# A change to a kernel

A Trainium2 kernel in raw Bass. Each change is traced through the code before it is run; then its result is given, and at the end why.

## The inputs

From the reference program:

~~~python
D_MODEL = 1024
BATCH = 1
SEQ = 256
DEPTH = 2
N_META = 16
GRID_W = 64
GLA_HEADS = 4
GLA_DK = 64
GLA_DV = 128
GLA_KEY = GLA_HEADS * GLA_DK
GLA_VAL = GLA_HEADS * GLA_DV
GLA_RANK = 16
GLA_TAU = 16.0
CHUNK = 64
ATT_HEADS = 8
ATT_KV_HEADS = 2
HEAD_DIM = 64
ATT_Q = ATT_HEADS * HEAD_DIM
ATT_KV = ATT_KV_HEADS * HEAD_DIM
Q_BLOCK = 128
ROPE_THETA = 10000.0
D_FF = 2816
EPS = 1e-6
IN_SIZES = (GLA_KEY, GLA_KEY, GLA_VAL, GLA_VAL, GLA_RANK, GLA_RANK,
            ATT_Q, ATT_KV, ATT_KV, D_MODEL, D_MODEL)
D_IN = sum(IN_SIZES)
SPLIT_POINTS = tuple(int(s) for s in np.cumsum(IN_SIZES)[:-1])
N_MIXERS = 2
N_CONV_LAYERS = (DEPTH + N_MIXERS - 1) // N_MIXERS
N_ATTN_LAYERS = DEPTH // N_MIXERS
CONV_WIDTH = 3
N_HEADS = 16
KV_LATENT = 128
N_IDX_HEADS = 8
IDX_DIM = 64
TOPK_MAX = 256
ATTN_IN_WIDTH = N_HEADS * KV_LATENT + KV_LATENT + N_IDX_HEADS * IDX_DIM + IDX_DIM + N_IDX_HEADS
N_BUCKETS = 32
MAX_DISTANCE = 128
N_GROUPS = 8
EXPERTS_PER_GROUP = 8
LN_EPS = 1e-5
def setup_inputs(seed=0):
    out = dict(first_inputs(seed))
    for name, value in second_inputs(seed + 1).items():
        if name != "x":
            out[name + "_2"] = value
    return out
def setup_inputs(seed=0):
    import zlib
    import numpy as np
    out = dict(_drawn_inputs(seed))
    spreads = {}
    factors = {'gla_gn': 3.408,
     'q_norm': 8.0,
     'k_norm': 8.0,
     'b_merge': 7.234,
     'kv_norm_g_2': 8.0,
     'kidx_ln_g_2': 6.977,
     'kidx_ln_b_2': 8.0,
     'router_bg_2': 8.0,
     'router_be_2': 8.0}
    for name, (base, spread) in spreads.items():
        noise = np.random.default_rng([zlib.crc32(name.encode()), seed]).standard_normal(out[name].shape)
        drawn = base * np.exp(spread * noise) if base else spread * noise
        out[name] = __import__('jax').numpy.asarray(drawn.astype(out[name].dtype))
    for name, factor in factors.items():
        out[name] = (out[name] * factor).astype(out[name].dtype)
    return out
~~~

## The kernel

This version passes the check below. Parts that the changes do not touch are left out, as marked.

~~~python
from contextlib import ExitStack
import numpy as np
import concourse.bass as bass
from concourse import mybir
ALU = mybir.AluOpType
ACT = mybir.ActivationFunctionType
AX = mybir.AxisListType
F32 = mybir.dt.float32
F32R = mybir.dt.float32r
I32 = mybir.dt.int32
P = 128
D = 1024
KD = D // P
SEQ, META = 256, 16
T = SEQ + META
TILES = [(0, 128), (128, 128), (256, 16)]
FF = 2816
NF = FF // P
# ... lines 19 to 29 left out
MORE = 16
NBLK = NE + MORE
GROUP = 4
NG0, NG = NE // GROUP, NBLK // GROUP
# ... lines 34 to 39 stand in the diff
    def __init__(self):
        self.at, self.n = {}, 0
    def add(self, name, n):
        self.at[name] = (self.n, n)
        self.n += n
    def __call__(self, buf, name, rows=P):
        a, n = self.at[name]
        return buf[0:rows, a:a + n]
def const_layout():
    c = Layout()
    for name, n in (("mean_d", 128), ("eps_rms", 1), ("eps_ln", 1), ("ident", 128), ("ones", 128), ("mean128", 128),
                    ("mean64", 128), ("swap", 128), ("before", 128), ("sum4", 32), ("low", 64), ("high", 64),
                    ("cos", T), ("sin", T), ("cosq", T), ("sinq", T), ("restart", T),
                    ("causal", 512), ("future", 512), ("onehot", 384), ("rev8", 8), ("steps8", 8), ("iota", 128),
                    ("row32", 1), ("one", 64), ("blocks", MORE), ("first", NE), ("late", NE), ("groups", 4)):
# ... lines 55 to 124 left out
        self.w13, self.w2, self.sel, self.g_full, self.xg, self.up, self.hs, self.t = w13, w2, sel, g_full, xg, up, hs, t
        self.sg, self.ht, self.y, self.ys, self.put, self.added, self.ps, self.ss = sg, ht, y, ys, put, added, ps, ss
class Steps:
    def __init__(self, eng, own):
        self.eng, self.own, self.sent, self.seen, self.last = eng, own, {}, {}, None
    def done(self, ins, sem=None):
        sem = sem or self.own
        self.sent[sem] = self.sent.get(sem, 0) + 1
        ins.then_inc(sem, 1)
        self.last = (sem, self.sent[sem])
    def settle(self):
        self.eng.wait_ge(*self.last)
    def need(self, sem, k=1):
        self.seen[sem] = self.seen.get(sem, 0) + k
        self.eng.wait_ge(sem, self.seen[sem])
def weight_plan(w):
    plan = []
    def rows(src, a=None, b=None):
        v = src.rearrange("(k p) n -> p k n", p=P)
        return v if a is None else v[:, :, a:b]
# ... lines 145 to 154 left out
    def ffn(l, j):
        for g in range(NF // 2):
            def up(buf, g=g):
# ... lines 158 to 175 left out
        def query(buf, wi=wi):
# ... lines 177 to 184 left out
        def by_pair(buf, src=w["w_pb"][l]):
# ... lines 186 to 202 left out
    for c in range(4):
        def view(buf, c=c):
            v = buf[:, :].rearrange("p (k n) -> p k n", k=NH2)
            return [(v, rows(w["attn_w_out_2"][0], 256 * c, 256 * c + 256))]
        plan.append((("d_out", c), view))
    plan.append((("moe", 1), None))
    return plan
def chunk_plan(plan):
    chunks = []
    def add(label, view, k, cols):
# ... lines 213 to 219 stand in the diff
                        "p (m k n) -> p m k n", m=2, k=KD)[:, m, :, ft * P:(ft + 1) * P], KD, P)
        elif kind == "down":
            for dt in range(2):
                add(label, lambda buf, dt=dt: buf[:, 0:11 * 256].rearrange(
                    "p (k n) -> p k n", k=11)[:, :, dt * P:(dt + 1) * P], 11, P)
        elif kind == "conv":
            for q in (1, 2, 0):
                add(label, lambda buf, q=q: buf[:, 0:KD * 384].rearrange(
                    "p (k n) -> p k n", k=KD)[:, :, q * P:(q + 1) * P], KD, P)
        elif kind == "pa":
            for x in (("pb", label[1]), label):
                for kk in range(4):
                    add(x, lambda buf, kk=kk: buf[:, 0:SLOT].rearrange(
                        "p (k n) -> p k n", k=4)[:, :, kk * 2 * P:(kk + 1) * 2 * P], 4, 2 * P)
        elif kind in ("out", "convout", "d_q"):
            for m in range(4):
                add(label, lambda buf, m=m: buf[:, 0:SLOT].rearrange(
                    "p (k n) -> p k n", k=KD)[:, :, m * P:(m + 1) * P], KD, P)
        elif kind == "d_out":
            for m in range(2):
                for h in range(2):
                    add(label, lambda buf, m=m, h=h: buf[:, 0:SLOT].rearrange(
                        "p (k n) -> p k n", k=NH2)[:, KD * h:KD * h + KD, m * P:(m + 1) * P], KD, P)
    return chunks
STEPS = 26
QUARTERS_FIRST = 8
# ... lines 246 to 251 stand in the diff
STATE_STEPS = (7, 8, 9, 10)
OUT_STEPS = (12, 14, 16, 18)
MEAN_STEP = 24
GATE_BANKS, WOVEN_BANK = (5, 6), 7
# ... lines 256 to 259 left out
def build_model(nc, w, cst_dram, small_dram, h0_dram, table_dram, out_dram):
    CL, SL = const_layout(), small_layout()
    with ExitStack() as ctx:
# ... lines 263 to 268 left out
        def rounded(view):
            return bass.AP(tensor=twins[view.tensor.name], offset=view.offset, ap=view.ap)
        def part(view):
            return rounded(view).bitcast(F32)
        def sem(name):
            return ctx.enter_context(nc.semaphore(name))
        CST, SM = sb("CST", [P, CL.n]), sb("SM", [P, SL.n])
        H = sb("H", [P, KD, T])
        XN = sb("XN", [P, KD, T], twin=True)
        SQ = sb("SQ", [P, KD, T], twin=True)
# ... lines 279 to 281 left out
        RING_B = [sb(f"wring{i}", [P, SLOT], twin=True) for i in range(RING)]
        RING_B.append(sb("wring3", [P, HIGHS * CHUNK], twin=True))
        ARENA = sb("ARENA", [P, ARENA_N], twin=True)
        bank = [ctx.enter_context(nc.psum_tensor(f"bank{i}", [P, 512], F32)) for i in range(8)]
        X2, R2 = H[:, :, 0:SEQ], XN[:, :, 0:SEQ]
        def const(name, rows=P):
            return CL(CST, name, rows)
        def small(name, rows=P):
            return SL(SM, name, rows)
        class Arena:
            def __init__(self, start=0):
                self.n = start
            def __call__(self, *shape):
                n = int(np.prod(shape))
                v = ARENA[:, self.n:self.n + n]
                self.n += n
                assert self.n <= ARENA_N, self.n
                names = "abcd"[:len(shape)]
                kw = {names[i]: shape[i] for i in range(1, len(shape))}
                return v.rearrange(f"p ({' '.join(names)}) -> p {' '.join(names)}", **kw) if kw else v
        bank_full = {e: [sem(f"bank{b}_full_{e}") for b in range(8)] for e in ("act", "dve")}
        bank_free = {e: [sem(f"bank{b}_free_{e}") for b in range(8)] for e in ("act", "dve")}
        act_step, dve_step = sem("act_step"), sem("dve_step")
# ... lines 305 to 310 stand in the diff
        h_loaded, norm_loaded, small_loaded = sem("h_loaded"), sem("norm_constants_loaded"), sem("smalls_loaded")
        first_gate = sem("first_gate_weights_loaded")
        cst_loaded = sem("constants_loaded")
# ... lines 314 to 319 left out
        xn_ready = sem("xn_ready")
        gate_scaled, silu_ready = sem("gate_scaled"), sem("silu_ready")
        hid_ready = sem("hid_ready")
        a2d, a2p = sem("act_result_for_dve"), sem("act_result_for_pe")
        d2a, d2p = sem("dve_result_for_act"), sem("dve_result_for_pe")
# ... lines 325 to 332 left out
        for l in range(2):
            M.append(MoeSignals(
                w13=[sem(f"moe{l}_w13_ready{i}") for i in range(GROUP)],
                w2=[sem(f"moe{l}_w2_ready{i}") for i in range(GROUP)],
                **{k: sem(f"moe{l}_{name}") for k, name in (
                    ("sel", "select_ready"), ("g_full", "gather_full"), ("xg", "gathered"), ("up", "up_full"),
# ... lines 339 to 343 left out
        where, count, owner, n = {}, [0] * RING, [None] * RING, 0
        for label, view in plan:
            if view is None:
                where[label] = (0, 0, owner + [before_it])
                n, owner = 0, [None] * RING
                continue
            s = n % RING
            n += 1
            count[s] += 16 * (len(view(RING_B[s])) - (label == ("up", 0, 0, 0)))
# ... lines 353 to 358 stand in the diff
            high = RING_B[RING][:, at:at + k * n].rearrange("p (k n) -> p k n", k=k)
            return view(RING_B[where[label][0]]), high
        chunk_use = {}
        last_use = {}
        squared = {}
        a = Arena()
        HID, SG = a(NF, T), a(2, T)
        HIDH = Arena(a.n)(NF, T)
        SSR = Arena(a.n + NF * T)(2, T)
# ... lines 368 to 387 stand in the diff
        CK, CKN, CKT, KX, KN2, WI = a(SEQ), a(SEQ), a(2, P), a(SEQ), a(SEQ), a(2, 8)
        QI, Q2, O2 = a(4, SEQ), a(NH2, SEQ), a(NH2, SEQ)
        MSK = a(2, SEQ)
        SC, WK = Arena(a.n)(2, SEQ), Arena(a.n + 2 * SEQ)(2, SEQ)
# ... lines 392 to 394 left out
        a = Arena()
# ... lines 396 to 413 left out
        def _(pe):
            st = Steps(pe, None)
            held = {}
            def claim(b):
                if b in held:
                    st.need(bank_free[held.pop(b)][b])
            def products(b, reader, freer, groups):
                claim(b)
                for g in groups:
                    if g is None:
                        st.done(ins, rows_done)
                        st.settle()
                        continue
                    for i, (o, l, r) in enumerate(g):
                        ins = nc.tensor.matmul(o, l, r, start=(i == 0), stop=(i == len(g) - 1))
                st.done(ins, bank_full[reader][b])
                if freer:
                    held[b] = freer
            def turns(b, reader, freer, items):
                claim(b)
                for o, i in items:
                    n = i.shape[0]
                    ins = nc.tensor.transpose(o, i, const("ident", n)[:, 0:n])
                st.done(ins, bank_full[reader][b])
                if freer:
                    held[b] = freer
            def slot(label):
                s, ready, _ = where[label]
                pe.wait_ge(w_ready[s], ready)
                return RING_B[s]
            def used(label):
                last_use[label] = st.last
            progress = {"chunk": 0}
            def split_sum(o, tiles, start=True, stop=True, before=None, cols=slice(0, P), again=False):
                if not again:
# ... lines 449 to 455 stand in the diff
                    for j, (a_, x) in enumerate(((low, xh), (high, xl), (high, xh))):
                        ins = nc.tensor.matmul(o, rounded(a_[:, k, cols]), rounded(x),
                                               start=(start and k == 0 and j == 0),
                                               stop=(stop and k == len(tiles) - 1 and j == 2))
                return ins
            def chunk_done(ins, s):
# ... lines 462 to 472 stand in the diff
                return [x[:, k, 0:n] for k in range(KD)]
            def pairs(high, low, n, m=T):
                return [(high[:, k, 0:m], low[:, k, 0:m]) for k in range(n)]
            def column_means(b, wgt, tiles, reader, first=0):
                if first == 0:
                    claim(b)
                for k, x in enumerate(tiles, first):
                    st.need(sq_ready)
                    ins = nc.tensor.matmul(bank[b][:, 0:x.shape[1]], const(wgt), x, start=(k == 0), stop=(k == KD - 1))
                if k == KD - 1:
                    st.done(ins, bank_full[reader][b])
            def rms_norm(squares=SQ, n=T):
                column_means(7, "mean_d", rows(squares, n), "act")
            def layer_norm(b, order=range(KD)):
                claim(b)
# ... lines 488 to 494 left out
            def ffn(l, j):
                n = SEQ if (l, j) == (1, 1) else T
                tiles = pairs(SQ, XN, KD, n)
# ... lines 498 to 511 left out
                tiles = pairs(HIDH, HID, NF, n)
                for c in range(4):
                    for h in range(2):
                        for dt in range(2):
                            b = (4 if c % 2 == 0 else 0) + dt
                            if h == 0:
                                claim(b)
                            ins = split_sum(bank[b][:, 0:n], tiles[h * 11:h * 11 + 11], start=(h == 0), stop=(h == 1),
                                            before=(lambda f: st.need(hid_ready)) if (c, dt) == (0, 0) else None)
                            if h == 1:
                                chunk_done(ins, bank_full["dve"][b])
                                held[b] = "dve"
                            else:
                                chunk_done(ins, half_used)
                        if c > 0 and h == 0 and (l, j) != (0, 1):
# ... lines 527 to 590 stand in the diff
                units = [(h, t) for h in range(8) for t in range(3)]
                def scores(n):
                    h, t = units[n]
                    a_, nt = TILES[t]
                    hp = 64 * (h % 2)
                    products(n % 2, "dve", "dve",
                             [[(bank[n % 2][0:nt, 0:T], QR[hp:hp + 64, h // 2, a_:a_ + nt],
                                QR[hp:hp + 64, 4, :])]])
                def turn_rows(n):
                    h, t = units[n]
                    nt = TILES[t][1]
                    st.need(d2p)
                    turns(2 + n % 2, "dve", None,
                          [(bank[2 + n % 2][0:nk, kt * P:kt * P + nt], PR[0:nt, n % 3, c:c + nk])
                           for kt, (c, nk) in enumerate(TILES)])
                def values(n):
                    h, t = units[n]
                    a_, nt = TILES[t]
# ... lines 609 to 622 left out
                def keys_turned(t):
                    c, nt = TILES[t]
# ... lines 625 to 638 left out
                def meta_scores():
                    def one(d, h):
# ... lines 641 to 731 left out
                tiles = pairs(GAH, GA, KD)
# ... lines 733 to 759 left out
            def attention():
# ... lines 761 to 838 left out
                tiles = pairs(O2H, O2, NH2, SEQ)
# ... lines 840 to 846 left out
            def experts(l):
# ... lines 848 to 917 left out
                def group(i):
                    peeled = isinstance(i, int)
                    gather(i)
                    for u in range(GROUP):
# ... lines 922 to 929 left out
                        ins.then_inc(m.up, 1)
# ... lines 931 to 966 left out
        def _(act):
            st = Steps(act, act_step)
            A = nc.scalar.activation
            def mark(s):
                st.settle()
                st.done(act.nop(), s)
            def copy(out, b, view, s=None):
                st.need(bank_full["act"][b])
                st.done(A(out, view, ACT.Copy), s or bank_free["act"][b])
            progress = {"chunk": 0}
            def high_part():
                c = progress["chunk"]
                progress["chunk"] += 1
                s, ready, _ = where[chunks[c][0]]
                if c == 0:
                    act.wait_ge(first_gate, 16)
                else:
                    act.wait_ge(w_ready[s], ready)
                if c >= HIGHS:
                    act.wait_ge(*chunk_use[c - HIGHS])
                w_, high = chunk_views(c)
                st.done(A(rounded(high), w_, ACT.Copy), wh_ready)
# ... lines 989 to 1002 left out
            def deviation(out, b, eps, n, s):
                st.need(bank_full["act"][b])
                st.done(A(out, bank[b][:, 0:n], ACT.Sqrt, bias=const(eps)), s)
# ... lines 1006 to 1070 left out
            def gate_tile(l, g):
                b, at = GATE_BANKS[g % 2], l * 16 + g
                st.need(bank_full["act"][b])
                st.done(A((GA, GB)[g // 8][:, g % 8, :], bank[b][:, 0:T], ACT.Tanh, scale=0.5,
                          bias=small("bmerge")[:, at:at + 1]), bank_free["act"][b])
            def mixer(l):
                rms_norm()
# ... lines 1078 to 1108 stand in the diff
                A(QD[:, 1], GT[:, 2:4, :], ACT.Exp)
                A(KI[:, 1], GT[:, 2:4, :], ACT.Exp, scale=-1.0)
                A(KE[:, 0], EL[:, 0:2, :], ACT.Exp)
                A(KE[:, 1], KE[:, 1], ACT.Exp)
                st.done(A(DEC, BC[:, :, 63:256:64], ACT.Exp), a2d)
                if l == 0:
# ... lines 1115 to 1120 stand in the diff
                        h, t = units[n]
                        nt = TILES[t][1]
                        st.need(d2a)
                        st.done(A(PR[0:nt, n % 3, :], bank[n % 2][0:nt, 0:T], ACT.Exp,
                                  bias=ST1[0:nt, n % 8, 0:1], accum_out=ST1[0:nt, n % 8, 1:2]), a2d)
                    if 2 <= n < STEPS and units[n - 2][1] == 2 and units[n - 2][0] % 2 == 1:
                        hp = units[n - 2][0] // 2
                        b = 4
                        st.need(bank_full["act"][b])
                        st.done(A(BT[:, hp, :], bank[b][:, 0:T], ACT.Copy))
                        st.done(A(rounded(BTH[:, hp, :]), bank[b][:, 0:T], ACT.Copy), bank_free["act"][b])
                        mark(o_made)
# ... lines 1133 to 1144 stand in the diff
                mark(bank_free["act"][0])
                for i in range(15):
                    if 4 <= i < 8:
                        for k in (2 * i - 8, 2 * i - 7):
                            st.need(y_sum)
                            st.done(A(rounded(GAH[:, k, :]), bank[2 + k % 4][:, 0:T], ACT.Copy), y_high)
                    high_part()
# ... lines 1152 to 1170 left out
            def attention():
# ... lines 1172 to 1195 left out
                for n in range(len(units) + 3):
                    if n < len(units):
# ... lines 1198 to 1200 left out
                        st.done(A(PR2[:, n % 3, 0:ns], LG2[:, n % 2, 0:ns], ACT.Exp,
                                  scale=-1.0, bias=ST2[:, n % 8, 1:2], accum_out=ST2[:, n % 8, 2:3]), a2d)
# ... lines 1203 to 1215 left out
            def experts(l):
# ... lines 1217 to 1224 left out
                def rows_out(b):
                    act.wait_ge(m.y, b + 1)
                    atleast(act, m.added, b)
                    A(YS[:, :], DOWN[:, :], ACT.Copy).then_inc(m.ys, 1)
                def group(i):
                    peeled = isinstance(i, int)
                    for u in range(GROUP):
                        b = GROUP * i + u
                        act.wait_ge(m.up, b + 1)
                        atleast(act, m.t, b)
                        A(HS[:, :], UP[:, :], ACT.Copy).then_inc(m.hs, 1)
# ... lines 1236 to 1261 left out
        def _(dve):
# ... lines 1263 to 1265 left out
            def mark(s):
                st.settle()
                st.done(dve.nop(), s)
            def then(ins, s=None):
                st.done(ins, s)
                st.settle()
# ... lines 1272 to 1286 left out
            def normed(gain, at, out, s, n=T):
                st.need(std_ready)
                then(v.reciprocal(RS[:, 0:n], RS[:, 0:n]))
                for k in range(KD):
                    st.done(STT(out[:, k, 0:n], H[:, k, 0:n], small(gain)[:, at + k:at + k + 1], RS[:, 0:n],
                                ALU.mult, ALU.mult), s)
            def layer_norm(b, gain, bias, i):
                st.need(bank_full["dve"][b])
                for k in range(KD):
                    st.done(TT(R2[:, k, :], R2[:, k, :], bank[b][:, 0:SEQ], ALU.subtract), d2a)
                mark(bank_free["dve"][b])
                st.need(std_ready)
                then(v.reciprocal(RS[:, 0:SEQ], RS[:, 0:SEQ]))
                for k in range(KD + 1):
                    if k < KD:
                        st.done(TT(R2[:, k, :], R2[:, k, :], RS[:, 0:SEQ], ALU.mult))
                        scaled = st.last
                    if k > 0:
                        at = i * KD + k - 1
                        dve.wait_ge(*before)
                        st.done(TS(X2[:, k - 1, :], R2[:, k - 1, :], small(gain)[:, at:at + 1],
                                   small(bias)[:, at:at + 1], ALU.mult, ALU.add), x_tile)
                    before = scaled
            def sum_from(b, k):
# ... lines 1311 to 1316 stand in the diff
                            part(SQ[:, k, :]), ALU.mult, ALU.subtract), xn_ready)
            def ffn(l, j):
                if (l, j) == (0, 0):
# ... lines 1320 to 1324 left out
                for f in range(NF):
# ... lines 1326 to 1332 left out
                    then(TT(rounded(HIDH[:, f, 0:n]), SSR[:, f % 2, 0:n], bank[pair + 1][:, 0:n], ALU.mult),
                         bank_free["dve"][pair + 1])
                    st.done(TT(rounded(HID[:, f, 0:n]), HID[:, f, 0:n], part(HIDH[:, f, 0:n]), ALU.subtract), hid_ready)
                for c in range(4):
                    for dt in range(2):
                        b, k = (4 if c % 2 == 0 else 0) + dt, 2 * c + dt
                        st.need(bank_full["dve"][b])
                        st.done(STT(H[:, k, 0:n], bank[b][:, 0:n], 0.5, H[:, k, 0:n], ALU.mult, ALU.add), h_tile)
                        mark(bank_free["dve"][b])
# ... lines 1342 to 1397 stand in the diff
                    if n < len(units):
                        nt, s = TILES[units[n][1]][1], n % 8
                        st.need(bank_full["dve"][n % 2])
                        st.done(v.tensor_reduce(ST1[0:nt, s, 0:1], bank[n % 2][0:nt, 0:T], AX.X, ALU.max,
                                                negate=True), d2a)
                    if 1 <= n <= len(units):
                        m = n - 1
                        nt, s = TILES[units[m][1]][1], m % 8
                        st.need(a2d)
                        then(v.reciprocal(ST1[0:nt, s, 2:3], ST1[0:nt, s, 1:2]), bank_free["dve"][m % 2])
                        st.done(TS(PR[0:nt, m % 3, :], PR[0:nt, m % 3, :], ST1[0:nt, s, 2:3], None, ALU.mult), d2p)
                    if n >= 2:
                        m = n - 2
                        nt, b = TILES[units[m][1]][1], 2 + m % 2
# ... lines 1412 to 1415 left out
                    if n - 1 in KEY_STEPS:
                        t = KEY_STEPS.index(n - 1)
                        nt = TILES[t][1]
# ... lines 1419 to 1435 left out
                    if n - 1 in STATE_STEPS:
# ... lines 1437 to 1439 left out
                        for q in range(2):
# ... lines 1441 to 1446 left out
                            for tile in range(2):
                                cs = slice(tile * P, tile * P + P)
                                st.done(STT(ST[:, d, s, cs], ST[:, d, s - 1, cs], DEC[:, 2 * d + tile, c:c + 1],
                                            src[:, cs], ALU.mult, ALU.add),
                                        bank_free["dve"][WOVEN_BANK] if q == 1 and tile == 1 else None)
                            st.settle()
                    if n - 1 in OUT_STEPS:
# ... lines 1454 to 1459 stand in the diff
                    for i in range(2):
                        b, k = 2 + 2 * (kk % 2) + i, 2 * kk + i
                        st.need(bank_full["dve"][b])
                        st.done(STT(GB[:, k, :], GB[:, k, :], 1.0, bank[b][:, 0:T], ALU.add, ALU.mult),
                                bank_free["dve"][b])
                def head_scaled(h):
# ... lines 1466 to 1468 left out
                    st.done(STT(rounded(ATH[:, h, :]), AT[:, h, :], g, bank[b][:, 0:T], ALU.mult, ALU.mult))
                    then(STT(AT[:, h, :], AT[:, h, :], g, bank[b][:, 0:T], ALU.mult, ALU.mult), bank_free["dve"][b])
                    st.done(TT(rounded(AT[:, h, :]), AT[:, h, :], part(ATH[:, h, :]), ALU.subtract), heads_ready)
# ... lines 1472 to 1587 left out
            def experts(l):
# ... lines 1589 to 1619 left out
                then(v.tensor_tensor_scan(CNT[:, 1, :], const("one"), CNT[:, 0, :], 0.0, ALU.mult, ALU.add))
# ... lines 1621 to 1660 left out
                def select(i, done_before):
                    atleast(dve, m.ss, done_before)
                    atleast(dve, m.g_full, 2 * i)
                    for t in range(2):
                        TS(GS[:, t, :], const("iota"), SLC[:, t:t + 1], None, ALU.is_equal).then_inc(m.ss, 1)
# ... lines 1666 to 1726 left out
        def _(pool):
            st = Steps(pool, None)
            def low_parts(first, n):
                for c in range(first, first + n):
                    low, high = chunk_views(c)
                    pool.wait_ge(wh_ready, c + 1)
                    st.done(nc.gpsimd.tensor_tensor(rounded(low), low, part(high), ALU.subtract), wl_ready)
            n_q, n_out = (len([c for c in chunks if c[0][0] == kind]) for kind in ("d_q", "d_out"))
            at = len(chunks) - n_q - n_out
            def low_outputs(o, high, n, first=0):
                for h in range(first, n):
                    st.need(o_made)
                    st.done(nc.gpsimd.tensor_tensor(rounded(o[:, h, :]), o[:, h, :], part(high[:, h, :]),
                                                    ALU.subtract), xl_ready)
            done = 0
# ... lines 1742 to 1753 stand in the diff
            for h in range(0, NH2, 4):
                for t, dst in ((0, BIAS0), (1, BIAS1)):
                    n = P * (t + 1)
# ... lines 1757 to 1759 left out
            st.done(nc.gpsimd.tensor_tensor(rounded(R2), X2, part(SQ[:, :, 0:SEQ]), ALU.subtract), xl_ready)
            low_parts(at, n_q + HIGHS)
            low_outputs(O2, O2H, NH2)
            low_parts(at + n_q + HIGHS, n_out - HIGHS)
        @block.sync
        def _(sp):
# ... lines 1766 to 1776 left out
            def expert_weights(l, i, own):
                for u in range(GROUP):
                    b = GROUP * i + u
                    e = b if own else sp.value_load(IDS[0:1, bass.ds(b - NE, 1)], min_val=0, max_val=NE - 1)
                    sp.wait_ge(M[l].up, b - GROUP + 1)
# ... lines 1782 to 1785 left out
            for label, view in plan:
                s, _, before = where[label]
                if view is None:
# ... lines 1789 to 1796 left out
                    for u in range(GROUP):
                        sp.wait_ge(*last_use[first[u]])
                        load_w13(l, u, u)
                    if l == 0:
                        sp.wait_ge(*last_use["down", 1, 1, 3, 1])
# ... lines 1802 to 1812 left out
                if before is not None:
                    sp.wait_ge(*last_use[before])
# ... lines 1815 to 1826 left out
def pack_smalls(x):
# ... lines 1828 to 1832 left out
    def tiles(v):
# ... lines 1834 to 1836 left out
    put("gains", tiles(x["norm_gains"]))
# ... lines 1838 to 1852 left out
    a, _ = s.at["gla_w"]
# ... lines 1854 to 1873 left out
~~~

## The check

Each version is built for the chip and then run in the instruction-level simulator with its race detector on. The run must end, and the outputs must be finite and agree with the reference within bounds. A version can fail by a data race, a semaphore race, a deadlock, NaN or inf, wrong values, a read of memory that it has not written, or a refusal by the build. The simulator fills memory that was never written with NaN and refuses most reads of bytes that still belong to an earlier tile.

## Change 1, to the kernel above

~~~diff
--- before.py
+++ after.py
@@ -34,6 +34,10 @@
 RING = 3
 SLOT = 4096
 HIGHS, CHUNK = 3, 1408
+ROUNDED_BY_VECTOR = ("in4", "in0", "in1", "in2", "gate")
+QUERY_BANKS, KEY_BANK, GLA_BANKS = (2, 0, 4, 5), 1, (3, 6, 7, 3)
+VALUE_BANKS, TURN_BANKS, R_BANKS = (6, 7, 3, 6), (7, 3, 6), (7, 3, 6, 7)
+NORM_ORDER = ((4, KEY_BANK),) + tuple(enumerate(QUERY_BANKS))
 PUT_ORDER = (0, 4, 1, 5, 2, 6, 3, 7)
 SUM_ORDER = (0, 1, 4, 5, 2, 3, 6, 7)
 class Layout:
@@ -213,7 +217,11 @@
         chunks.append((label, k, cols, view))
     for label, _ in plan:
         kind = label[0]
-        if kind == "up":
+        if kind in ROUNDED_BY_VECTOR:
+            for m in range(4):
+                add(label, lambda buf, m=m: buf[:, :].rearrange(
+                    "p (k n) -> p k n", k=KD)[:, :, m * P:(m + 1) * P], KD, P)
+        elif kind == "up":
             for ft in range(2):
                 for m in range(2):
                     add(label, lambda buf, m=m, ft=ft: buf[:, 0:SLOT].rearrange(
@@ -246,6 +254,7 @@
 QUARTERS = [2 + (n % 4 == 3) if n < 24 else 1 for n in range(STEPS)]
 GATES_DONE = [range((QUARTERS_FIRST + sum(QUARTERS[:n])) // 4, (QUARTERS_FIRST + sum(QUARTERS[:n + 1])) // 4)
               for n in range(STEPS)]
+GATE_HIGHS = [1] + [n + 1 for n in range(STEPS) for g in GATES_DONE[n] if 2 <= g <= 12]
 KEY_STEPS = (1, 2, 3)
 SCORE_STEPS = (4, 5)
 META_STEP = 6
@@ -305,6 +314,7 @@
         w_ready = [sem(f"w_ready{i}") for i in range(RING)]
         half_used = sem("half_sum_done")
         wh_ready, wl_ready = sem("weights_high_ready"), sem("weights_low_ready")
+        wv_ready, zn_ready = sem("weights_low_ready_by_vector"), sem("mixer_input_ready")
         x_made, xh_ready, xl_ready = sem("split_input_ready"), sem("input_high_ready"), sem("input_low_ready")
         xa_ready, o_made = sem("attention_input_high_ready"), sem("head_output_ready")
         x_at = {}
@@ -353,6 +363,11 @@
             where[label] = (s, count[s], owner[s])
             owner[s] = before_it = label
         chunks = chunk_plan(plan)
+        by_vector = [c[0][0] in ROUNDED_BY_VECTOR for c in chunks]
+        low_at = []
+        for c in range(len(chunks)):
+            n_vector = sum(by_vector[:c + 1])
+            low_at.append((wv_ready, n_vector) if by_vector[c] else (wl_ready, c + 1 - n_vector))
         def chunk_views(c):
             label, k, n, view = chunks[c]
             at = c % HIGHS * CHUNK
@@ -368,20 +383,21 @@
         BROW = RW.rearrange("p k n -> p (k n)")[:, 0:ROW]
         WARM = ARENA[:, ARENA_N - 2:ARENA_N]
         a = Arena()
-        QK, VA, RA, LR, VB = a(4, T), a(3, 512), a(4, T), a(T), a(3, 128)
+        KET = Arena(0)(3, 2, 256)
+        QK, LR, _ = a(4, T), a(T), a(176)
+        VA, RA, VB = a(3, 512), a(4, T), a(3, 128)
         QR, GA, GB, BT, AT = a(5, T), a(KD, T), a(KD, T), a(4, T), a(4, T)
         PR, PT, ST1 = a(3, T), a(2, 3, 128), a(8, 4)
         GT, BC, EL = a(4, T), a(4, T), a(4, T)
-        QB, XR = Arena(a.n)(5, T), Arena(a.n + 5 * T)(5, T)
+        QB, XR = GB[:, 0:5, :], GA[:, 3:8, :]
         QD, KI = a(2, 2, T), a(2, 2, T)
         HSQ = Arena(a.n)(KD, T)
         KE = a(2, 2, T)
         BTH, ATH, GAH = GT, BC, GB
-        KET = SQ[:, 0:6, :].rearrange("p a b -> p (a b)")[:, 0:1536].rearrange("p (a b c) -> p a b c", a=3, b=2)
+        S2, VT = Arena(a.n)(5, T), Arena(a.n + 5 * T)(4, T)
         ST = a(2, 4, 256)
         ATT, ATT2, ATM, DEC = a(8, 64), a(8, 64), a(2, 64), a(4, 4)
-        OSQ, OSTD = EL, SQ[:, 6, :]
-        S2 = SQ[:, 0:5, :]
+        OSQ, OSTD = EL, a(T)
         a = Arena()
         CV_C, CV_U, CV_T, CV_V, CV_H = a(2, SEQ), a(2, SEQ + 2), a(2, SEQ), a(KD, SEQ), a(KD, SEQ)
         a = Arena()
@@ -449,7 +465,7 @@
                     progress["chunk"] += 1
                 c = progress["chunk"] - 1
                 low, high = chunk_views(c)
-                pe.wait_ge(wl_ready, c + 1)
+                pe.wait_ge(*low_at[c])
                 for k, (xh, xl) in enumerate(tiles):
                     if before:
                         before(k)
@@ -462,11 +478,11 @@
                 st.done(ins, s)
                 chunk_use[progress["chunk"] - 1] = st.last
                 last_use[chunks[progress["chunk"] - 1][0]] = st.last
-            def split_products(b, reader, tiles):
+            def split_products(b, reader, tiles, freer=None, before=None):
                 claim(b)
                 n = tiles[0][0].shape[1]
-                chunk_done(split_sum(bank[b][:, 0:n], tiles), bank_full[reader][b])
-                held[b] = reader
+                chunk_done(split_sum(bank[b][:, 0:n], tiles, before=before), bank_full[reader][b])
+                held[b] = freer or reader
             def cols_of(label, n):
                 return slot(label)[:, 0:KD * n].rearrange("p (k n) -> p k n", k=KD)
             def rows(x, n=T):
@@ -527,64 +543,60 @@
                             column_means(7, "mean_d", rows(SQ, n)[2 * c - 2:2 * c], "act", 2 * c - 2)
                 if (l, j) != (0, 1):
                     column_means(7, "mean_d", rows(SQ, n)[KD - 2:], "act", KD - 2)
-            def gate_quarters(l):
+            def gate_quarters():
                 for g in range(16):
-                    v, b, m = cols_of(("gate", l, g // 4), 512), GATE_BANKS[g % 2], g % 4
+                    b = GATE_BANKS[g % 2]
                     claim(b)
+                    c = progress["chunk"]
+                    progress["chunk"] += 1
+                    low, high = chunk_views(c)
+                    pe.wait_ge(*low_at[c])
                     for k in range(KD):
-                        ins = nc.tensor.matmul(bank[b][:, 0:T], v[:, k, m * P:(m + 1) * P], XN[:, k, :], start=(k == 0),
-                                               stop=(k == KD - 1))
+                        for j, (a_, x) in enumerate(((low, SQ), (high, XN), (high, SQ))):
+                            ins = nc.tensor.matmul(bank[b][:, 0:T], rounded(a_[:, k, :]), rounded(x[:, k, :]),
+                                                   start=(k == 0 and j == 0), stop=(k == KD - 1 and j == 2))
                         if k in (1, 3, 5):
                             yield
-                    st.done(ins, bank_full["act"][b])
+                    chunk_done(ins, bank_full["act"][b])
                     held[b] = "act"
-                    if m == 3:
-                        used(("gate", l, g // 4))
                     yield
             def mixer(l):
-                st.need(xn_ready, KD)
-                gates = gate_quarters(l)
+                st.need(zn_ready, KD)
+                gates = gate_quarters()
                 v = cols_of(("in3", l), 304)
+                products(KEY_BANK, "act", "dve",
+                         [[(bank[KEY_BANK][:, 0:T], v[:, k, 48:176], x) for k, x in enumerate(rows(XN))]])
                 products(0, "dve", "dve",
                          [[(bank[0][0:48, 0:T], v[:, k, 0:48], x) for k, x in enumerate(rows(XN))]])
-                products(1, "act", "dve", [[(bank[1][:, 0:T], v[:, k, 48:176], x) for k, x in enumerate(rows(XN))]])
                 products(3, "act", "act",
                          [[(bank[3][0:nt, t * P:(t + 1) * P], XN[:, k, a:a + nt], v[:, k, 176:304])
                            for k in range(KD)] for t, (a, nt) in enumerate(TILES)])
                 used(("in3", l))
-                v = cols_of(("in4", l), 512)
-                for m in range(4):
-                    products(4 + m, "act", "dve",
-                             [[(bank[4 + m][:, 0:T], v[:, k, m * P:(m + 1) * P], x) for k, x in enumerate(rows(XN))]])
-                used(("in4", l))
-                v = cols_of(("in0", l), 512)
-                for m in range(4):
-                    products(m, "act", "act",
-                             [[(bank[m][:, 0:T], v[:, k, m * P:(m + 1) * P], x) for k, x in enumerate(rows(XN))]])
-                used(("in0", l))
                 for i in range(4):
                     d, tile = i // 2, i % 2
                     products(4 + i, "dve", "dve",
                              [[(bank[4 + i][:, 0:T],
                                 small("gla_w")[32 * d:32 * d + 16, l * 256 + tile * P:l * 256 + tile * P + P],
                                 LR[32 * d:32 * d + 16, :])]])
-                for i in range(5):
-                    products(i, "act", None, [[(bank[i][:, 0:T], const("mean64"), S2[:, i, :])]])
-                v = cols_of(("in1", l), 512)
-                for t, (a_, nt) in enumerate(TILES):
-                    b = (6, 7, 6)[t]
-                    products(b, "act", "act",
-                             [[(bank[b][0:nt, :], XN[:, k, a_:a_ + nt], v[:, k, :]) for k in range(KD)]])
-                used(("in1", l))
-                for i in range(5):
+                tiles = pairs(SQ, XN, KD)
+                for m, b in enumerate(QUERY_BANKS):
+                    split_products(b, "act", tiles, "dve", (lambda k: st.need(xn_ready)) if m == 0 else None)
+                for m, b in enumerate(GLA_BANKS):
+                    split_products(b, "act", tiles)
+                    if m == 0:
+                        for i, mb in NORM_ORDER:
+                            products(mb, "act", None, [[(bank[mb][:, 0:T], const("mean64"), S2[:, i, :])]])
+                for b in VALUE_BANKS:
+                    split_products(b, "act", tiles)
+                for i, b in NORM_ORDER:
                     st.need(d2p)
-                    products(i, "dve", "dve", [[(bank[i][:, 0:T], const("swap"), XR[:, i, :])]])
-                v = cols_of(("in2", l), 512)
-                for m in range(4):
-                    b = (6, 7)[m % 2]
-                    products(b, "act", "act",
-                             [[(bank[b][:, 0:T], v[:, k, m * P:(m + 1) * P], x) for k, x in enumerate(rows(XN))]])
-                used(("in2", l))
+                    products(b, "dve", "dve", [[(bank[b][:, 0:T], const("swap"), XR[:, i, :])]])
+                st.need(a2p)
+                for b, (a_, nt) in zip(TURN_BANKS, TILES):
+                    turns(b, "act", "act",
+                          [(bank[b][0:nt, m * P:(m + 1) * P], VT[:, m, a_:a_ + nt]) for m in range(4)])
+                for b in R_BANKS:
+                    split_products(b, "act", tiles)
                 for _ in range(QUARTERS_FIRST):
                     next(gates)
                 st.need(d2p)
@@ -1078,31 +1090,47 @@
                 if l == 0:
                     act.wait_ge(cst_loaded, 16)
                     act.wait_ge(small_loaded, 16)
-                st.need(bank_full["act"][1])
-                st.done(A(S2[:, 4, :], bank[1][:, 0:T], ACT.Square), a2d)
+                for k in range(KD):
+                    st.need(zn_ready)
+                    st.done(A(rounded(SQ[:, k, :]), XN[:, k, :], ACT.Copy), xh_ready)
+                st.need(bank_full["act"][KEY_BANK])
+                st.done(A(S2[:, 4, :], bank[KEY_BANK][:, 0:T], ACT.Square), a2d)
+                for _ in range(HIGHS):
+                    high_part()
                 st.need(bank_full["act"][3])
                 st.done(A(VB[:, 0:2, :], bank[3][:, 0:256].rearrange("p (a b) -> p a b", a=2), ACT.Copy))
                 st.done(A(VB[0:META, 2, :], bank[3][0:META, 256:384], ACT.Copy), bank_free["act"][3])
-                for i in range(4):
-                    st.need(bank_full["act"][4 + i])
-                    st.done(A(S2[:, i, :], bank[4 + i][:, 0:T], ACT.Square), a2d)
-                for m in range(4):
-                    copy(QK[:, m, :], m, bank[m][:, 0:T])
-                for i in range(5):
-                    deviation(S2[:, i, :], i, "eps_rms", T, a2d)
-                for t, (a_, nt) in enumerate(TILES):
-                    b = (6, 7, 6)[t]
+                for i, b in enumerate(QUERY_BANKS):
+                    st.need(bank_full["act"][b])
+                    st.done(A(S2[:, i, :], bank[b][:, 0:T], ACT.Square), a2d)
+                    high_part()
+                for m, b in enumerate(GLA_BANKS):
+                    copy(QK[:, m, :], b, bank[b][:, 0:T])
+                    high_part()
+                    if m == 0:
+                        for i, mb in NORM_ORDER:
+                            deviation(S2[:, i, :], mb, "eps_rms", T, a2d)
+                    elif m == 1:
+                        st.need(d2a)
+                        st.done(A(EL, GT, ACT.Abs))
+                        absolute = st.last
+                    elif m == 2:
+                        act.wait_ge(*absolute)
+                        st.done(A(EL, EL, ACT.Exp, scale=-1.0))
+                        exponential = st.last
+                    else:
+                        act.wait_ge(*exponential)
+                        st.done(A(EL, EL, ACT.Ln, bias=const("one")[:, 0:1]), a2d)
+                for m, b in enumerate(VALUE_BANKS):
+                    copy(VT[:, m, :], b, bank[b][:, 0:T])
+                    high_part()
+                mark(a2p)
+                for t, (b, (a_, nt)) in enumerate(zip(TURN_BANKS, TILES)):
                     copy(VA[0:nt, t, :], b, bank[b][0:nt, :])
-                st.need(d2a)
-                st.done(A(EL, GT, ACT.Abs))
-                st.settle()
-                st.done(A(EL, EL, ACT.Exp, scale=-1.0))
-                st.settle()
-                st.done(A(EL, EL, ACT.Ln, bias=const("one")[:, 0:1]), a2d)
-                for m in range(4):
-                    b = (6, 7)[m % 2]
+                for m, b in enumerate(R_BANKS):
                     st.need(bank_full["act"][b])
                     st.done(A(RA[:, m, :], bank[b][:, 0:T], ACT.Silu), bank_free["act"][b])
+                    high_part()
                 st.need(d2a)
                 A(QD[:, 0], BC[:, 0:2, :], ACT.Exp)
                 A(KI[:, 0], BC[:, 0:2, :], ACT.Exp, scale=-1.0)
@@ -1115,6 +1143,8 @@
                     store_bias_rows()
                 for g in range(QUARTERS_FIRST // 4):
                     gate_tile(l, g)
+                    if g == 0:
+                        high_part()
                 units = [(h, t) for h in range(8) for t in range(3)]
                 for n in range(STEPS + 1):
                     if n < len(units):
@@ -1133,12 +1163,14 @@
                     if n > 0:
                         for g in GATES_DONE[n - 1]:
                             gate_tile(l, g)
+                    for _ in range(GATE_HIGHS.count(n)):
+                        high_part()
                     if n - 1 in OUT_STEPS:
                         h = OUT_STEPS.index(n - 1)
                         st.need(bank_full["act"][WOVEN_BANK])
                         st.done(A(OSQ[:, h, :], bank[WOVEN_BANK][:, 0:T], ACT.Square), sq_ready)
                         squared[l, h] = st.last
-                    if n in (22, 23, 24):
+                    if n in (22, 24, 26):
                         high_part()
                 st.need(bank_full["act"][0])
                 st.done(A(OSTD, bank[0][:, 0:T], ACT.Sqrt, bias=const("eps_rms")), a2d)
@@ -1311,6 +1343,12 @@
                 st.need(bank_full["dve"][b])
                 st.done(STT(R2[:, k, :], X2[:, k, :], ALPHA, bank[b][:, 0:SEQ], ALU.mult, ALU.add), sum_tile)
                 mark(bank_free["dve"][b])
+            vector_chunks = iter([c for c in range(len(chunks)) if by_vector[c]])
+            def low_part():
+                c = next(vector_chunks)
+                low, high = chunk_views(c)
+                dve.wait_ge(wh_ready, c + 1)
+                st.done(TT(rounded(low), low, part(high), ALU.subtract), wv_ready)
             def gained_low(k, at):
                 st.need(xh_ready)
                 st.done(STT(rounded(XN[:, k, :]), H[:, k, :], small("gains")[:, at + k:at + k + 1],
@@ -1342,56 +1380,76 @@
                         if (l, j) == (0, 1):
                             gained_low(k, 3 * KD)
             def mixer(l):
-                normed("gains", (l * 3 + 1) * KD, XN, xn_ready)
+                normed("gains", (l * 3 + 1) * KD, XN, zn_ready)
                 if l == 0:
                     dve.wait_ge(cst_loaded, 16)
                     dve.wait_ge(small_loaded, 16)
                 if l == 0:
                     then(TS(small("bmerge"), small("bmerge"), 0.5, None, ALU.mult))
+                def query_out(i, b):
+                    st.need(a2d)
+                    st.done(v.tensor_copy(QB[:, i, :], bank[b][:, 0:T]), bank_free["dve"][b])
+                query_out(4, KEY_BANK)
                 st.need(bank_full["dve"][0])
                 st.done(v.tensor_copy(LR[0:16, :], bank[0][0:16, 0:T]))
                 st.done(v.tensor_copy(LR[32:48, :], bank[0][32:48, 0:T]), bank_free["dve"][0])
-                for i, b in ((4, 1), (0, 4), (1, 5), (2, 6), (3, 7)):
-                    st.need(a2d)
-                    st.done(v.tensor_copy(QB[:, i, :], bank[b][:, 0:T]), bank_free["dve"][b])
+                for _ in range(HIGHS):
+                    low_part()
+                dve.wait_ge(*last_use[("in3", l)])
+                for k in range(KD):
+                    st.need(xh_ready)
+                    st.done(TT(rounded(XN[:, k, :]), XN[:, k, :], part(SQ[:, k, :]), ALU.subtract), xn_ready)
                 for i in range(4):
                     st.need(bank_full["dve"][4 + i])
                     st.done(TS(GT[:, i, :], bank[4 + i][:, 0:T], small("gla_b")[:, l * 4 + i:l * 4 + i + 1], None,
                                ALU.add), bank_free["dve"][4 + i])
                 st.settle()
                 st.done(TS(BC, GT, 0.0, None, ALU.min), d2a)
-                for i in range(5):
+                for i, b in enumerate(QUERY_BANKS):
+                    query_out(i, b)
+                    low_part()
+                low_part()
+                for n, (i, b) in enumerate(NORM_ORDER):
                     st.need(a2d)
                     then(v.reciprocal(S2[:, i, :], S2[:, i, :]))
                     g = small("qn" if i < 4 else "kn")[:, l:l + 1]
                     st.done(STT(XR[:, i, :], QB[:, i, :], g, S2[:, i, :], ALU.mult, ALU.mult), d2p)
-                st.settle()
-                for i in range(5):
-                    cos, sin = (const("cosq"), const("sinq")) if i < 4 else (const("cos"), const("sin"))
-                    st.done(TT(QR[:, i, :], XR[:, i, :], cos, ALU.mult))
-                    st.need(bank_full["dve"][i])
-                    then(TT(QB[:, i, :], bank[i][:, 0:T], sin, ALU.mult), bank_free["dve"][i])
-                    st.done(TT(QR[:, i, :], QR[:, i, :], QB[:, i, :], ALU.add), None if i < 4 else d2p)
+                    if n in (1, 3, 4):
+                        low_part()
+                low_part()
                 st.need(a2d)
                 then(TT(GT, BC, EL, ALU.subtract))
                 then(TS(GT, GT, 1.0 / 16.0, None, ALU.mult))
                 for i in range(4):
                     st.done(v.tensor_tensor_scan(BC[:, i, :], const("restart"), GT[:, i, :], 0.0, ALU.mult, ALU.add))
                 st.settle()
-                def chunks(x):
+                low_part()
+                def chunks_of(x):
                     return x[:, 0:SEQ].rearrange("p (c n) -> p c n", c=4)
                 for i in range(4):
                     total = BC[:, i, 63:256:64].unsqueeze(2).to_broadcast([P, 4, 64])
-                    st.done(TT(chunks(EL[:, i, :]), total, chunks(BC[:, i, :]), ALU.subtract))
+                    st.done(TT(chunks_of(EL[:, i, :]), total, chunks_of(BC[:, i, :]), ALU.subtract))
                     st.done(TT(EL[:, i, SEQ:T], BC[:, i, T - 1:T].to_broadcast([P, META]), BC[:, i, SEQ:T],
                                ALU.subtract))
                 then(TT(KE[:, 1], BC[:, 2:4, :], GT[:, 2:4, :], ALU.subtract))
                 st.done(TT(GT[:, 2:4, :], EL[:, 2:4, :], GT[:, 2:4, :], ALU.add), d2a)
+                for n, (i, b) in enumerate(NORM_ORDER):
+                    cos, sin = (const("cosq"), const("sinq")) if i < 4 else (const("cos"), const("sin"))
+                    st.done(TT(QR[:, i, :], XR[:, i, :], cos, ALU.mult))
+                    st.need(bank_full["dve"][b])
+                    then(TT(QB[:, i, :], bank[b][:, 0:T], sin, ALU.mult), bank_free["dve"][b])
+                    st.done(TT(QR[:, i, :], QR[:, i, :], QB[:, i, :], ALU.add), None if n < 4 else d2p)
+                    if n in (0, 2):
+                        low_part()
+                low_part()
                 st.need(a2d)
                 for d in range(2):
                     st.done(STT(QD[:, d], QD[:, d], 0.125, QK[:, 0:2, :], ALU.mult, ALU.mult))
                     st.done(TT(KI[:, d], KI[:, d], QK[:, 2:4, :], ALU.mult))
                     st.done(TT(KE[:, d], KE[:, d], QK[:, 2:4, :], ALU.mult), gla_ready if d else None)
+                    low_part()
+                low_part()
+                low_part()
                 units = [(h, t) for h in range(8) for t in range(3)]
                 WB = bank[WOVEN_BANK]
                 for n in range(len(units) + 2):
@@ -1454,6 +1512,8 @@
                         h = OUT_STEPS.index(n - 1)
                         dve.wait_ge(*squared[l, h])
                         st.done(TT(AT[:, h, :], WB[:, 0:T], RA[:, h, :], ALU.mult), bank_free["dve"][WOVEN_BANK])
+                    for _ in range(GATE_HIGHS.count(n - 1)):
+                        low_part()
                 st.need(a2d)
                 st.done(v.reciprocal(OSTD, OSTD), d2p)
                 def gated(kk):
@@ -1742,12 +1802,13 @@
             for l in range(2):
                 n_ffn = len([c for c in chunks if c[0][0] in ("up", "down") and c[0][1:3] == (l, 0)])
                 low_parts(done, n_ffn)
+                done += n_ffn + len([c for c in chunks if c[0][0] in ROUNDED_BY_VECTOR and c[0][1] == l])
                 low_outputs(BT, BTH, 3)
-                low_parts(done + n_ffn, HIGHS)
+                low_parts(done, 2)
                 low_outputs(BT, BTH, 4, 3)
                 n_mixer = len([c for c in chunks if c[0][0] in ("pa", "pb", "out") and c[0][1] == l])
-                low_parts(done + n_ffn + HIGHS, n_mixer + n_ffn - HIGHS)
-                done += 2 * n_ffn + n_mixer
+                low_parts(done + 2, n_mixer + n_ffn - 2)
+                done += n_mixer + n_ffn
             low_parts(done, at - done)
             pool.wait_ge(tbl_w, 16 * COPIES)
             pool.wait_ge(x_tile, x_at["attention"])
~~~

### Trace

1. The hunks in order.
 - Constants: `ROUNDED_BY_VECTOR`, bank tables and `NORM_ORDER`.
 - `chunk_plan`: in4, in0, in1, in2 and gate become four 128-column chunks per label.
 - `GATE_HIGHS`: a schedule for 12 gate conversions.
 - Semaphores: `wv_ready` and `zn_ready`.
 - `low_at`: (semaphore, value) per chunk.
 - Arena: KET over QK/LR/pad, QB in GB, XR in GA, S2 and VT over ST/ATT, OSTD its own.
 - PE: `low_at` wait, `split_products` with freer and before, gates with three products, mixer reordered.
 - ACT: copies XN to SQ, adds `high_part` calls, spreads Abs/Exp/Ln, writes VT.
 - DVE: `low_part`, XN low parts, moved bias, norm and rotation work.
 - Pool: skips the vector chunks; prefetch 3 becomes 2.

2. Chunk counts. A layer has 16 + 16 = 32 vector chunks. ACT makes 3+4+4+4+4 = 19, one after gate tile 0 makes 20, and `GATE_HIGHS` has 1 + 11 = 12, so 32. Its values come to 1,2,4,6,8,9,11,13,15,16,18,20, all inside 0..26. DVE makes 3+4+1+3+1+1+2+1+2+2 = 20 before its loop and 12 inside, so 32. The counts agree.

3. Does a high part overwrite a live slot? `act.wait_ge(*chunk_use[c - HIGHS])` asks for chunk c-3. Gate 5 at n=2 follows gate tile 2; gate 15 at n=20 follows gate tile 12; the three pb chunks at 22, 24, 26 need gates 13, 14, 15, done at steps 21, 23, 25. Each wait is already met by an earlier `gate_tile`, so this makes no cycle.

4. Low-part semaphores. Only DVE increments `wv_ready`, only Pool `wl_ready`; the value for a Pool chunk is `c + 1 - n_vector`. Pool advances `done` by n_ffn + 32, takes 2, then n_mixer + n_ffn - 2. All three remaining pieces tile the sequence without a gap.

5. XN and SQ. ACT writes `rounded(SQ[:, k, :])` after `zn_ready`; DVE overwrites XN[k] after `xh_ready` and `dve.wait_ge(*last_use[("in3", l)])`, the last in3 product. PE takes `xn_ready` eight times through `before`, once per tile of m=0. The old reader of XN is finished before the overwrite.

6. a2d order. ACT sends key square, four query squares, five deviations in `NORM_ORDER`, Ln, DEC. DVE needs one for `query_out(4, ...)`, four for the queries, five in `NORM_ORDER`, one for EL, one for QD/KI. The sequences match.

7. Arena. QK, LR and 176 columns make 1088+272+176 = 1536, just KET's 3*2*256. The end of the mixer's arena moves from 23616 to 24064 words. `ARENA_N` is in a line left out, so the limit cannot be judged. KET follows the last QK read by way of `gla_ready`. XR in GA[3:8] is read before the loop, and gate tile 3 comes at n=4 behind `d2a`. VT and S2 are dead when ST and ATT are first written in the woven steps.

8. VT. ACT writes four copies, each followed by `high_part`, then `mark(a2p)` settles on the last high copy. PE waits `st.need(a2p)` before the transposes. The Trainium skill's page on PSUM gives ScalarE a strict FIFO queue, and the settled copy stands behind all four; further, claims of banks 7, 3, 6 take the copies' own frees. No fault shows here.

9. Removed PE blocks. The in4 block used banks 4-7 and the in0 block banks 0-3, both between in3 and the `gla_w` products. Which waits went with them? `products(0, "dve", "dve", ...)` leaves `held[0] = "dve"`, so the old in0 block at m=0 ran `claim(0)`, which is `st.need(bank_free["dve"][0])`. DVE raises that on the second LR copy: `st.done(v.tensor_copy(LR[32:48, :], bank[0][32:48, 0:T]), bank_free["dve"][0])`. So the old claim of bank 0 also told PE that LR was written.

10. The new PE order is KEY_BANK 1, bank 0, bank 3, `used(("in3", l))`, then at once `products(4 + i, "dve", "dve", ...)` with moving operand `LR[32 * d:32 * d + 16, :]`. Does any wait between cover LR? For i=0 `claim(4)` consumes at most the free left by the FFN's c=2 down tile, an earlier DVE mark. For i=1 the same holds for bank 5. Banks 6 and 7 carry no hold from bank 0's reader. `products` has no other wait when no group is None. The earlier `st.need(zn_ready, KD)` precedes even the in3 products.

11. Is the wait made good later? `QUERY_BANKS = (2, 0, 4, 5)` claims bank 0 at m=1, after all four LR products have been issued. `xn_ready` comes at m=0, also after them. So the LR reads have nothing ordering them behind the DVE writes.

12. Does timing perhaps hide it? DVE first does `query_out(4, KEY_BANK)`, needing `a2d` from ACT's key square, then needs bank 0 full, then copies LR. PE goes on from bank 0 through 24 bank-3 matmuls to the LR read without hearing from DVE. Even when the copies win that race in time, no semaphore path leads from them to PE. The bytes at words 1088..1359 of ARENA otherwise hold the FFN's HID values, finite and stale, so on a chip wrong decay gates would be the numerical effect.

13. Weighing. Layer 0's first `gla_w` product reads LR while the DVE write to the same bytes is unordered: this holds on every schedule, and the race detector meets it before any output is compared. The arena limit stays unknown and gives no printed evidence of refusal; wrong values on a chip would be only the sequel. The forecast is a data race on LR between TensorE and VectorE.

Verdict before the run: it fails with a data race (chance of passing: 4 in 100).

### Result

The version failed with a data race.

~~~text
RaceCondition: Single-core race (core 0)
READ(ARENA) without proper synchronization with prior op WRITE(ARENA) which is DVE instruction #139, but this READ is only synchronized with DVE instructions through #136.
Prior Instruction I-16635 : DVE TensorCopy wait:S[bank0_full_dve]>=14 out=[dt.float32@ARENA_set+1088:[[24128, 16], [1, 272]]] in=[dt.float32@bank0_set:[[512, 16], [1, 272]]]  update:S[dve_step]++1
Current Instruction I-1833 :  PE Matmult wait:S[bank4_free_dve]>=2 out=[dt.float32@bank4_set:[[512, 128], [1, 272]]] in=[dt.float32@ARENA_set+1088:[[24128, 16], [1, 272]], dt.float32@SM_set+471:[[983, 16], [1, 128]]] start_tensor_calc=True stop_tensor_calc=True tile_size=(32, 128) tile_position=(0, 0)  update:S[bank4_full_dve]++1
~~~

## Trying a fix

Steps 9 to 12 found it. The read is PE's Matmult I-1833 at ARENA word 1088, `LR`, into bank 4; the write is DVE #139, the copy to `LR[0:16, :]`, while PE is covered only through #136. A repair can make PE await bank 0's DVE free before the `gla_w` products; `claim(0)` does so without a new count.

~~~diff
--- before.py
+++ after.py
@@ -573,4 +573,5 @@
                            for k in range(KD)] for t, (a, nt) in enumerate(TILES)])
                 used(("in3", l))
+                claim(0)
                 for i in range(4):
                     d, tile = i // 2, i % 2
~~~

The second LR copy raises `bank_free["dve"][0]`, behind the first on DVE, so all four `gla_w` products follow both. The hold is popped, so bank 0's query claim waits for nothing more, and its counts stay. DVE needs only the key square and bank 0 full to get there, so no cycle arises. The message's row of 24128 holds the arena's 24064 words. The remaining risk is a second fault in the woven steps, whose lines are partly left out. Chance of passing: 77 in 100.

The patched version passed the check.

The run confirms the repair in the simulator; the patched version was not run on a chip. The patch cures the fault and keeps the change. The first two `gla_w` products, which read `LR[0:16, :]`, now also wait for the second copy; no other overlap goes. The forecast's "DVE needs only the key square and bank 0 full" is incomplete: in layer 0 DVE also waits for `cst_loaded` and `small_loaded` first.

## Why change 1 failed

A read of SBUF by one engine is ordered behind another engine's write only through semaphore waits, direct or in a chain, that lead back to the write or to something ordered after it; a wait for the output bank orders the read of an operand only if the free that it takes is itself ordered after the operand's write. Before the change, the in0 block's `claim(0)` gave that order, and the `gla_w` claims of banks 4 to 7 gave it again through the frees of the query copies, which follow the `LR` copies on DVE.

By the rule in the Trainium skill's architecture overview, engines run in parallel and only semaphores order them, so a chip could read stale `LR` (not run).

The trace in hindsight. The forecast was right. Steps 9 to 11 decided it, and they hold. Step 9 names only one of the lost waits: in the old code the `gla_w` products' claims of banks 4 to 7 also waited for the frees of the in4 query copies, which the vector engine issued after the `LR` copies. The counts hold: 32 conversions a layer, 24 bank-3 matmuls, an arena end of 24064 words. Step 7 left the limit open because `ARENA_N` is not printed; the row stride in the message shows that the arena fits. The patched version passed, so no second fault lay behind this one in the check. Step 12's stale HID values remain not run.

To carry over. When a change moves blocks that claim a PSUM bank, list what each removed claim also proved: a free raised by a copy out of the bank may have been the only order for later reads of the copied data.
